# A change to a kernel

A Trainium2 kernel in Tile. Each change is traced through the code before it is run; then its result is given, and at the end why.

## The inputs

From the reference program:

~~~python
D_MODEL = 2048
BATCH = 1
SEQ = 256
DEPTH = 1
D_RNN = 2048
N_RNN_BLOCKS = 8
RNN_BLOCK = D_RNN // N_RNN_BLOCKS
CONV_WIDTH = 4
LRU_C = 8.0
N_Q_HEADS = 32
N_KV_HEADS = 4
HEAD_DIM = 64
Q_GROUP = N_Q_HEADS // N_KV_HEADS
WINDOW = 128
ATTN_BLOCK = 128
ROPE_THETA = 10000.0
D_FF = 4 * D_MODEL
RMS_EPS = 1e-6
NEG_INF = -1e30
IN_SPLITS = (D_RNN, D_RNN, N_Q_HEADS * HEAD_DIM, N_KV_HEADS * HEAD_DIM, N_KV_HEADS * HEAD_DIM, D_MODEL, D_MODEL)
IN_OFFSETS = tuple(int(o) for o in np.cumsum(IN_SPLITS)[:-1])
D_IN = int(sum(IN_SPLITS))
kernel_name = "hybrid_rglru_swa_sink_gated_block"
_drawn_inputs = setup_inputs
def setup_inputs(seed: int = 0) -> dict:
    key = jax.random.key(seed)
    ks = jax.random.split(key, 20)
    f32 = jnp.float32
    L = DEPTH
    def nrm(k, shape, scale):
        return jax.random.normal(k, shape, f32) * scale
    def gain(k):
        return 1.0 + 0.05 * jax.random.normal(k, (L, D_MODEL), f32)
    x = jax.random.normal(ks[0], (BATCH, SEQ, D_MODEL), f32)
    positions = jnp.broadcast_to(jnp.arange(SEQ, dtype=jnp.int32)[None, :], (BATCH, SEQ))
    u = jax.random.uniform(ks[9], (L, D_RNN), f32, 0.9, 0.999)
    a0 = u ** (1.0 / LRU_C)
    lru_lambda = jnp.log(a0) - jnp.log1p(-a0)
    return {
        "x": x,
        "positions": positions,
        "norm_mix_pre": gain(ks[1]),
        "w_in": nrm(ks[2], (L, D_MODEL, D_IN), D_MODEL ** -0.5),
        "conv_w": nrm(ks[3], (L, CONV_WIDTH, D_RNN), CONV_WIDTH ** -0.5),
        "conv_b": nrm(ks[4], (L, D_RNN), 0.01),
        "w_rg_a": nrm(ks[5], (L, N_RNN_BLOCKS, RNN_BLOCK, RNN_BLOCK), RNN_BLOCK ** -0.5),
        "b_rg_a": nrm(ks[6], (L, D_RNN), 0.01),
        "w_rg_x": nrm(ks[7], (L, N_RNN_BLOCKS, RNN_BLOCK, RNN_BLOCK), RNN_BLOCK ** -0.5),
        "b_rg_x": nrm(ks[8], (L, D_RNN), 0.01),
        "lru_lambda": lru_lambda,
        "attn_sinks": nrm(ks[10], (L, N_Q_HEADS), 0.5),
        "w_rnn_proj": nrm(ks[11], (L, D_RNN, D_MODEL), D_RNN ** -0.5),
        "w_attn_proj": nrm(ks[12], (L, N_Q_HEADS * HEAD_DIM, D_MODEL), (N_Q_HEADS * HEAD_DIM) ** -0.5),
        "w_out": nrm(ks[13], (L, D_MODEL, D_MODEL), D_MODEL ** -0.5),
        "norm_mix_post": gain(ks[14]),
        "norm_mlp_pre": gain(ks[15]),
        "w_mlp_up": nrm(ks[16], (L, D_MODEL, D_FF), D_MODEL ** -0.5),
        "w_mlp_down": nrm(ks[17], (L, D_FF, D_MODEL), D_FF ** -0.5),
        "norm_mlp_post": gain(ks[18]),
    }
def setup_inputs(seed=0):
    import zlib
    import numpy as np
    out = dict(_drawn_inputs(seed))
    spreads = {}
    factors = {'b_rg_a': 40.888, 'b_rg_x': 23.429, 'attn_sinks': 3.938}
    for name, (base, spread) in spreads.items():
        noise = np.random.default_rng([zlib.crc32(name.encode()), seed]).standard_normal(out[name].shape)
        drawn = base * np.exp(spread * noise) if base else spread * noise
        out[name] = __import__('jax').numpy.asarray(drawn.astype(out[name].dtype))
    for name, factor in factors.items():
        out[name] = (out[name] * factor).astype(out[name].dtype)
    return out
~~~

## The kernel

This version passes the check below.

~~~python
import numpy as np
import concourse.bass as bass
import concourse.tile as tile
from concourse import mybir
from concourse.masks import make_identity
F32 = mybir.dt.float32
F32R = mybir.dt.float32r
I32 = mybir.dt.int32
AF = mybir.ActivationFunctionType
ALU = mybir.AluOpType
AX = mybir.AxisListType
P = 128
D = 2048
S = 256
TB = 2
KT = 16
NH, NKV, HD = 32, 4, 64
DFF = 8192
EPS = 1e-6
NEG = -1e30
TWO_PI = 6.283185307179586476925286766559
WRAW, WHALF, T2 = 2, 5, 10
def two_pi_parts():
    parts, lsb, rest = [], 2.0 ** -3, TWO_PI
    for _ in range(7):
        c = float(np.floor(rest / lsb) * lsb)
        parts.append(c)
        rest -= c
        lsb *= 2.0 ** -6
    return parts
class Stream:
    def __init__(self, nc, pool, chunks):
        self.nc, self.pool, self.chunks = nc, pool, chunks
        self.raw, self.parts = {}, {}
        self.loaded = self.split = 0
        self.at = 0
    def load_to(self, n):
        while self.loaded < min(n, len(self.chunks)):
            t = self.pool.tile([P, 2048], F32, tag="wraw", bufs=WRAW, name=f"wraw{self.loaded}")
            self.nc.sync.dma_start(t, self.chunks[self.loaded])
            self.raw[self.loaded] = t
            self.loaded += 1
    def split_to(self, n):
        while self.split < min(n, 2 * len(self.chunks)):
            j = self.split
            self.load_to(j // 2 + 1)
            src = self.raw[j // 2][:, (j % 2) * 1024 : (j % 2) * 1024 + 1024]
            hi = self.pool.tile([P, 1024], F32R, tag="whi", bufs=WHALF, name=f"whi{j}")
            lo = self.pool.tile([P, 1024], F32R, tag="wlo", bufs=WHALF, name=f"wlo{j}")
            self.nc.scalar.copy(hi, src)
            self.nc.vector.tensor_tensor(lo, src, hi.bitcast(F32), ALU.subtract)
            self.parts[j] = (hi, lo)
            self.split += 1
    def half(self):
        j = self.at
        self.at += 1
        self.load_to(j // 2 + WRAW + 1)
        self.split_to(j + WHALF)
        return self.parts.pop(j)
def layer(tc, x, pos_t, pos_row, inv_freq, vecs, sinks, gains, w_kv, w_q, w_xy, w_rg, w_g, w_rp, w_ap, w_out,
          w_up, w_dn, out):
    nc = tc.nc
    from contextlib import ExitStack
    ctx = ExitStack()
    enter = ctx.enter_context
    const = enter(tc.tile_pool(name="const", bufs=1))
    big = enter(tc.tile_pool(name="big", bufs=12))
    wpool = enter(tc.tile_pool(name="w", bufs=2))
    psa = enter(tc.tile_pool(name="psa", bufs=2, space=bass.MemoryType.PSUM))
    mm = nc.tensor.matmul
    chunks = [w_kv[i] for i in range(4)]
    for g in range(NKV):
        chunks += [w_q[4 * g + i] for i in range(4)]
        chunks += [w_g[16 + 4 * g + i] for i in range(4)]
    def xy_chunks(m):
        return [w_xy[4 * m + i] for i in range(4)] + [w_xy[16 + 4 * m + i] for i in range(4)]
    chunks += xy_chunks(0)
    chunks += [w_ap[i] for i in range(16)]
    for m in range(1, 4):
        chunks += [w_rg[m - 1]] + xy_chunks(m)
    chunks += [w_g[0], w_g[1], w_rg[3], w_g[2], w_g[3]]
    for p in range(8):
        chunks += [w_rp[2 * p], w_rp[2 * p + 1]]
        if p < 6:
            chunks += [w_g[2 * p + 4], w_g[2 * p + 5]]
    chunks += [w_out[i] for i in range(16)]
    for f in range(2):
        chunks += [w_up[32 * f + i] for i in range(32)]
        for n in range(2):
            chunks += [w_dn[(2 * f + n) * 16 + i] for i in range(16)]
    ws = Stream(nc, wpool, chunks)
    def unit(name, dt=F32R):
        return big.tile([P, 4, 2, S], dt, tag="U8", name=name)
    def units(name):
        return [unit(f"{name}{i}") for i in range(4)]
    def bank(pool, name):
        return pool.tile([P, 512], F32, tag=pool.name, name=name)
    waiting = []
    def pump(n=1):
        for _ in range(n):
            while waiting:
                try:
                    next(waiting[0])
                    break
                except StopIteration:
                    waiting.pop(0)
    def a_tile(dst, acts):
        for half in range(2):
            hi, lo = ws.half()
            for k in range(8):
                kt = half * 8 + k
                a = acts[kt // 4][:, kt % 4]
                c = slice(k * P, k * P + P)
                mm(dst, hi[:, c], a[:, 0, :], start=kt == 0, stop=False)
                mm(dst, hi[:, c], a[:, 1, :], start=False, stop=False)
                mm(dst, lo[:, c], a[:, 0, :], start=False, stop=kt == KT - 1)
            pump()
    def b_step(banks, acts, kt, hi, lo, last, tbs=(0, 1)):
        a = acts[kt // 4][:, kt % 4]
        first = kt == 0
        nb = len(banks[0])
        for tb in tbs:
            t = slice(tb * P, tb * P + P)
            for n in range(nb):
                mm(banks[tb][n], a[:, 0, t], hi[:, n * 512 : n * 512 + 512], start=first, stop=False)
            for n in range(nb):
                mm(banks[tb][n], a[:, 0, t], lo[:, n * 512 : n * 512 + 512], start=False, stop=False)
            for n in range(nb):
                mm(banks[tb][n], a[:, 1, t], hi[:, n * 512 : n * 512 + 512], start=False, stop=last)
    def b_pass512(acts, name):
        banks = [[bank(psb, f"{name}{tb}")] for tb in range(TB)]
        for j in range(8):
            hi, lo = ws.half()
            for i in range(2):
                c = slice(i * 512, i * 512 + 512)
                b_step(banks, acts, 2 * j + i, hi[:, c], lo[:, c], 2 * j + i == KT - 1)
            if j % 2:
                pump()
        return [b[0] for b in banks]
    def transpose_split(nat, dst, ident):
        for tb in range(TB):
            t = slice(tb * P, tb * P + P)
            for q in range(4):
                ps = bank(psm, "ptr")
                for i in range(4):
                    nc.tensor.transpose(ps[:, i * P : i * P + P], nat(tb, 4 * q + i), ident)
                p3 = ps.rearrange("p (a b) -> p a b", a=4)
                hi = dst[q][:, :, 0, t]
                nc.scalar.copy(hi, p3)
                nc.vector.tensor_tensor(dst[q][:, :, 1, t], p3, hi.bitcast(F32), ALU.subtract)
    ctx1 = ExitStack()
    pa = ctx1.enter_context(tc.tile_pool(name="pa", bufs=1))
    psb = ctx1.enter_context(tc.tile_pool(name="psb", bufs=2, space=bass.MemoryType.PSUM))
    psm = ctx1.enter_context(tc.tile_pool(name="psm", bufs=4, space=bass.MemoryType.PSUM))
    def flat(t):
        return t.rearrange("p a b c -> p (a b c)")
    x_nat = [flat(unit(f"x{tb}", F32)) for tb in range(TB)]
    gain, junk = flat(unit("gain", F32)), flat(unit("junk", F32))
    x_v = x.rearrange("(t p) d -> t p d", p=P)
    for tb in range(TB):
        nc.sync.dma_start(x_nat[tb], x_v[tb])
    nc.sync.dma_start(gain, gains[0].partition_broadcast(P))
    ws.load_to(WRAW)
    ident = const.tile([P, P], F32, name="ident")
    make_identity(nc, ident)
    eps = const.tile([P, 1], F32, name="eps")
    nc.vector.memset(eps, EPS)
    st = const.tile([P, 32], F32, name="st")
    pos_i = pa.tile([P, TB], I32, name="pos_i")
    nc.sync.dma_start(pos_i, pos_t)
    ifr = pa.tile([P, 32], F32, name="ifr")
    nc.sync.dma_start(ifr, inv_freq.partition_broadcast(P))
    sink = pa.tile([P, NH], F32, name="sink")
    nc.sync.dma_start(sink, sinks.partition_broadcast(P))
    vec = pa.tile([P, 8, KT], F32, name="vec")
    nc.sync.dma_start(vec, vecs.rearrange("p (a b) -> p a b", a=8))
    for tb in range(TB):
        nc.scalar.activation(junk, x_nat[tb], AF.Square, accum_out=st[:, tb : tb + 1])
        nc.scalar.activation(st[:, 2 + tb : 3 + tb], st[:, tb : tb + 1], AF.Sqrt, bias=eps, scale=1.0 / D)
        nc.vector.reciprocal(st[:, 4 + tb : 5 + tb], st[:, 2 + tb : 3 + tb])
        for q in range(4):
            c = slice(q * 512, q * 512 + 512)
            nc.vector.scalar_tensor_tensor(x_nat[tb][:, c], x_nat[tb][:, c], st[:, 4 + tb : 5 + tb], gain[:, c],
                                           ALU.mult, ALU.mult)
    hT = units("hT")
    transpose_split(lambda tb, k: x_nat[tb][:, k * P : k * P + P], hT, ident)
    mask1 = pa.tile([P, S], F32, name="mask1")
    nc.gpsimd.memset(mask1, 0.0)
    nc.gpsimd.affine_select(out=mask1, in_=mask1, compare_op=ALU.is_gt, fill=NEG, base=0, pattern=[[1, S]],
                            channel_multiplier=-1)
    nc.gpsimd.affine_select(out=mask1, in_=mask1, compare_op=ALU.is_ge, fill=NEG, base=P, pattern=[[-1, S]],
                            channel_multiplier=1)
    mask0 = mask1[:, P:S]
    def small(name, shape, dt=F32):
        return pa.tile(shape, dt, name=name)
    posf = small("posf", [P, TB])
    nc.vector.tensor_copy(posf, pos_i)
    ang = small("ang", [P, TB, 32])
    for tb in range(TB):
        nc.vector.tensor_scalar(ang[:, tb, :], ifr, posf[:, tb : tb + 1], None, ALU.mult)
    turns = small("turns", [P, TB, 32])
    nc.vector.tensor_scalar(turns, ang, 1.0 / TWO_PI, None, ALU.mult)
    nc.vector.tensor_scalar(turns, turns, 12582912.0, 12582912.0, ALU.add, ALU.subtract)
    for part in two_pi_parts():
        nc.vector.scalar_tensor_tensor(ang, turns, -part, ang, ALU.mult, ALU.add)
    nc.vector.tensor_scalar(ang, ang, 3.1415925, -3.1415925, ALU.min, ALU.max)
    sn = small("sn", [P, TB, 32])
    nc.scalar.activation(sn, ang, AF.Sin)
    cc = small("cc", [P, TB, 2, 32])
    ss = small("ss", [P, TB, 2, 32])
    hs = small("hs", [P, TB, 32])
    nc.scalar.activation(hs, ang, AF.Sin, scale=0.5)
    nc.vector.tensor_tensor(hs, hs, hs, ALU.mult)
    for i in range(2):
        nc.vector.tensor_scalar(cc[:, :, i, :], hs, -2.0, 1.0, ALU.mult, ALU.add)
        nc.vector.tensor_scalar(ss[:, :, i, :], sn, 1.0 - 2.0 * i, None, ALU.mult)
    def t2(name, dt=F32):
        return pa.tile([P, 512], dt, tag="t2", bufs=T2, name=name)
    def rope(ps, tb, heads, dsts):
        a, b = t2("ra"), t2("rb")
        n = heads * HD
        p3 = ps.rearrange("p (h d) -> p h d", h=heads)
        a3 = a[:, :n].rearrange("p (h d) -> p h d", h=heads)
        b3 = b[:, :n].rearrange("p (h d) -> p h d", h=heads)
        c3 = cc[:, tb].rearrange("p a b -> p (a b)").unsqueeze(1).to_broadcast([P, heads, HD])
        s3 = ss[:, tb].rearrange("p a b -> p (a b)").unsqueeze(1).to_broadcast([P, heads, HD])
        nc.vector.tensor_tensor(a3, p3, c3, ALU.mult)
        nc.vector.tensor_tensor(b3, p3, s3, ALU.mult)
        for d in dsts:
            nc.vector.tensor_tensor(d[:, :, 0:32], a3[:, :, 0:32], b3[:, :, 32:64], ALU.add)
            nc.vector.tensor_tensor(d[:, :, 32:64], a3[:, :, 32:64], b3[:, :, 0:32], ALU.add)
    v_sb = pa.tile([P, TB, 256], F32, name="v_sb")
    kT = pa.tile([P, NKV, S], F32, name="kT")
    def keys_values(banks):
        for tb in range(TB):
            nc.scalar.copy(v_sb[:, tb, :], banks[tb][:, 256:512])
            k2 = t2("k2")
            k4 = k2.rearrange("p (g c d) -> p g c d", g=NKV, c=2)
            rope(banks[tb][:, 0:256], tb, NKV, [k4[:, :, 0, :], k4[:, :, 1, :]])
            yield
            ps = bank(psm, "pk")
            for g in range(NKV):
                nc.tensor.transpose(ps[:, g * P : g * P + P], k2[:, g * P : g * P + P], ident)
            nc.scalar.copy(kT[:, :, tb * P : tb * P + P], ps.rearrange("p (g t) -> p g t", g=NKV))
            yield
    yatt = []
    def attention(g, banks):
        qT = pa.tile([P, 4, S], F32, tag="qT", bufs=2, name=f"qT{g}")
        for tb in range(TB):
            qr = t2("qr")
            rope(banks[tb], tb, 8, [qr.rearrange("p (h d) -> p h d", h=8)])
            yield
            ps = bank(psm, "pq")
            for i in range(4):
                nc.tensor.transpose(ps[:, i * P : i * P + P], qr[:, i * P : i * P + P], ident)
            nc.scalar.copy(qT[:, :, tb * P : tb * P + P], ps.rearrange("p (g t) -> p g t", g=4))
        yatt.append(unit(f"yatt{g}"))
        for tb in range(TB):
            yield
            nk = 1 + tb
            w = P * nk
            per = 512 // w
            room = flat(unit("s", F32)).rearrange("p (n c) -> p n c", c=512)
            if tb:
                room_p = flat(unit("pT", F32)).rearrange("p (n c) -> p n c", c=512)
            else:
                room_p = room[:, 2:4, :]
            stat = pa.tile([P, 4, 8], F32, tag="stat", bufs=3, name="stat")
            sk = sink[:, 8 * g : 8 * g + 8]
            tiles = []
            for par in range(2):
                r0 = par * HD
                for j in range(4 // per):
                    ps = bank(psm, "sc")
                    for i in range(per):
                        h = j * per + i
                        mm(ps[:, i * w : i * w + w], qT[r0 : r0 + HD, h, tb * P : tb * P + P],
                           kT[r0 : r0 + HD, g, 0:w], start=True, stop=True)
                    at = par * 4 + j * per
                    s3 = room[:, at // per, :].rearrange("p (h k) -> p h k", h=per)
                    mk = (mask1 if tb else mask0).unsqueeze(1).to_broadcast([P, per, w])
                    nc.vector.scalar_tensor_tensor(s3, ps.rearrange("p (h k) -> p h k", h=per), HD ** -0.5, mk,
                                                   ALU.mult, ALU.add)
                    nc.vector.tensor_reduce(stat[:, 0, at : at + per], s3, AX.X, ALU.max)
                    tiles.append((s3, at))
                if tb:
                    yield
            nc.vector.tensor_tensor(stat[:, 0, :], stat[:, 0, :], sk, ALU.max)
            nc.vector.tensor_scalar(stat[:, 1, :], stat[:, 0, :], -1.0, None, ALU.mult)
            nc.vector.tensor_tensor(stat[:, 2, :], sk, stat[:, 1, :], ALU.add)
            nc.scalar.activation(stat[:, 2, :], stat[:, 2, :], AF.Exp)
            for s3, at in tiles:
                for i in range(per):
                    c = slice(at + i, at + i + 1)
                    nc.scalar.activation(s3[:, i, :], s3[:, i, :], AF.Exp, bias=stat[:, 1, c],
                                         accum_out=stat[:, 3, c])
            nc.vector.tensor_tensor(stat[:, 2, :], stat[:, 2, :], stat[:, 3, :], ALU.add)
            nc.vector.reciprocal(stat[:, 2, :], stat[:, 2, :])
            for s3, at in tiles:
                nc.vector.tensor_tensor(s3, s3, stat[:, 2, at : at + per].unsqueeze(2).to_broadcast([P, per, w]),
                                        ALU.mult)
            yield
            pT = {}
            for par in range(2):
                for kb in range(nk):
                    ps = bank(psm, "pt")
                    for h in range(4):
                        s3, at = tiles[par * (4 // per) + h // per]
                        nc.tensor.transpose(ps[:, h * P : h * P + P], s3[:, h % per, kb * P : kb * P + P], ident)
                    t = room_p[:, par * nk + kb, :]
                    nc.scalar.copy(t, ps)
                    pT[par, kb] = t
            yield
            po = bank(psm, "po")
            for kb in range(nk):
                for par in range(2):
                    mm(po[par * HD : par * HD + HD, :], v_sb[:, kb, g * HD : g * HD + HD], pT[par, kb],
                       start=kb == 0, stop=kb == nk - 1)
            p3 = po.rearrange("p (h t) -> p h t", h=4)
            hi = yatt[g][:, :, 0, tb * P : tb * P + P]
            nc.scalar.copy(hi, p3)
            nc.vector.tensor_tensor(yatt[g][:, :, 1, tb * P : tb * P + P], p3, hi.bitcast(F32), ALU.subtract)
    waiting.append(keys_values(b_pass512(hT, "kv")))
    def wide(t):
        return t.rearrange("p (f t) -> p f t", f=2)
    m1 = []
    for g in range(NKV):
        waiting.append(attention(g, b_pass512(hT, f"q{g}")))
        m1.append(pa.tile([P, 4, S], F32, tag="m1", bufs=4, name=f"m1{g}"))
        for i in range(2):
            pg = bank(psa, "pga")
            for f in range(2):
                a_tile(wide(pg)[:, f, :], hT)
            nc.scalar.activation(m1[g][:, 2 * i : 2 * i + 2, :], wide(pg), AF.Tanh, scale=0.5)
    lam = vec[:, 7, :]
    spa = small("spa", [P, KT])
    spe = small("spe", [P, KT])
    spy = small("spy", [P, KT])
    spq = small("spq", [P, KT])
    cpos = small("cpos", [P, KT])
    cneg = small("cneg", [P, KT])
    bh = small("bh", [P, 2, KT])
    nc.vector.tensor_scalar(spa, lam, -1.0, None, ALU.mult)
    nc.vector.tensor_tensor(spe, spa, lam, ALU.min)
    nc.scalar.activation(spe, spe, AF.Exp)
    nc.vector.tensor_scalar(spy, spe, 2.0, None, ALU.add)
    nc.vector.reciprocal(spy, spy)
    nc.vector.tensor_tensor(spy, spy, spe, ALU.mult)
    nc.vector.tensor_tensor(spe, spy, spy, ALU.mult)
    nc.vector.tensor_scalar(spq, spe, 1.0 / 15.0, None, ALU.mult)
    for k in (13.0, 11.0, 9.0, 7.0, 5.0, 3.0):
        nc.vector.scalar_tensor_tensor(spq, spq, 1.0 / k, spe, ALU.add, ALU.mult)
    nc.vector.scalar_tensor_tensor(spq, spq, 1.0, spy, ALU.add, ALU.mult)
    nc.vector.tensor_scalar(spa, spa, 0.0, 4.0, ALU.max, ALU.mult)
    nc.vector.scalar_tensor_tensor(cpos, spq, 8.0, spa, ALU.mult, ALU.add)
    nc.vector.tensor_scalar(cneg, cpos, -1.0, None, ALU.mult)
    nc.vector.tensor_scalar(bh, vec[:, 5:7, :], 0.5, None, ALU.mult)
    rst_i = small("rst_i", [P, S], I32)
    nc.sync.dma_start(rst_i, pos_row.partition_broadcast(P))
    rst = small("rst", [P, S])
    keep = small("keep", [P, S])
    nc.vector.tensor_copy(rst, rst_i)
    nc.vector.tensor_scalar(keep, rst, 0.0, None, ALU.not_equal)
    nc.vector.tensor_scalar(rst, rst, 0.0, None, ALU.is_equal)
    yrnn = []
    rnn = {}
    GC = 0.044715
    GS = 0.7978845608028654
    def conv(n, xc):
        px = bank(psa, "px")
        p3 = wide(px)
        for f in range(2):
            a_tile(p3[:, f, :], hT)
        x3 = wide(xc)
        for f in range(2):
            c = 2 * n + f
            nc.scalar.activation(x3[:, f, :], p3[:, f, :], AF.Identity, bias=vec[:, 4, c : c + 1],
                                 scale=vec[:, 3, c : c + 1])
            for back in (1, 2, 3):
                nc.vector.scalar_tensor_tensor(x3[:, f, back:], p3[:, f, : S - back],
                                               vec[:, 3 - back, c : c + 1], x3[:, f, back:], ALU.mult, ALU.add)
        xs = pa.tile([P, 2, 2, S], F32R, tag="xs", bufs=2, name="xs")
        nc.scalar.copy(xs[:, :, 0, :], x3)
        nc.vector.tensor_tensor(xs[:, :, 1, :], x3, xs[:, :, 0, :].bitcast(F32), ALU.subtract)
        rnn[n] = [xc, xs]
    def gelu(n, th):
        py = bank(psa, "py")
        for f in range(2):
            a_tile(wide(py)[:, f, :], hT)
        u = t2("u")
        nc.scalar.activation(u, py, AF.Square)
        nc.vector.scalar_tensor_tensor(u, u, 1.0 / GC, py, ALU.add, ALU.mult)
        nc.scalar.activation(th, u, AF.Tanh, scale=GS * GC)
        nc.vector.scalar_tensor_tensor(th, th, 1.0, py, ALU.add, ALU.mult)
        rnn[n].append(th)
    def gates(m):
        hold = []
        for n in (2 * m, 2 * m + 1):
            hi, lo = ws.half()
            xc, xs, th = rnn.pop(n)
            room = flat(unit("room", F32))
            ga, gx, a, s = [room[:, i * 512 : i * 512 + 512] for i in range(4)]
            for gate, g in enumerate((ga, gx)):
                pg = bank(psa, "pg")
                for f in range(2):
                    for k in range(2):
                        c0 = (gate * 2 + k) * 256 + f * P
                        c = slice(c0, c0 + P)
                        dst = wide(pg)[:, f, :]
                        mm(dst, hi[:, c], xs[:, k, 0, :], start=k == 0, stop=False)
                        mm(dst, hi[:, c], xs[:, k, 1, :], start=False, stop=False)
                        mm(dst, lo[:, c], xs[:, k, 0, :], start=False, stop=k == 1)
                for f in range(2):
                    ch = 2 * n + f
                    nc.scalar.activation(wide(g)[:, f, :], wide(pg)[:, f, :], AF.Tanh,
                                         bias=bh[:, gate, ch : ch + 1], scale=0.5)
            for f in range(2):
                ch = 2 * n + f
                nc.scalar.activation(wide(a)[:, f, :], wide(ga)[:, f, :], AF.Exp, bias=cneg[:, ch : ch + 1],
                                     scale=cneg[:, ch : ch + 1])
                nc.scalar.activation(wide(s)[:, f, :], wide(ga)[:, f, :], AF.Tanh, bias=cpos[:, ch : ch + 1],
                                     scale=cpos[:, ch : ch + 1])
            bc = [P, 2, S]
            nc.vector.tensor_tensor(wide(a), wide(a), keep.unsqueeze(1).to_broadcast(bc), ALU.mult)
            nc.vector.tensor_tensor(wide(s), wide(s), rst.unsqueeze(1).to_broadcast(bc), ALU.max)
            nc.scalar.activation(ga, a, AF.Square)
            nc.vector.scalar_tensor_tensor(s, ga, 1.0, s, ALU.add, ALU.mult)
            nc.vector.scalar_tensor_tensor(gx, gx, 1.0, xc, ALU.add, ALU.mult)
            hold.append((n, a, gx, s, th, ga))
        for n, a, gx, s, th, h in hold:
            nc.scalar.activation(s, s, AF.Sqrt, scale=0.25)
        y = unit(f"yrnn{m}")
        yrnn.append(y)
        for n, a, gx, s, th, h in hold:
            nc.vector.tensor_tensor(gx, gx, s, ALU.mult)
            for f in range(2):
                c = slice(f * S, f * S + S)
                nc.vector.tensor_tensor_scan(h[:, c], a[:, c], gx[:, c], 0.0, ALU.mult, ALU.add)
            nc.vector.scalar_tensor_tensor(th, th, 0.5, h, ALU.mult, ALU.mult)
            e = 2 * (n % 2)
            hi = y[:, e : e + 2, 0, :]
            nc.scalar.copy(hi, wide(th))
            nc.vector.tensor_tensor(y[:, e : e + 2, 1, :], wide(th), hi.bitcast(F32), ALU.subtract)
    def recur(m):
        room = flat(unit("xct", F32)).rearrange("p (n c) -> p n c", c=512)
        for i in range(2):
            conv(2 * m + i, room[:, i, :])
        for i in range(2):
            gelu(2 * m + i, room[:, 2 + i, :])
    recur(0)
    pump(99)
    for p in range(8):
        pp = bank(psa, "pp")
        for f in range(2):
            a_tile(wide(pp)[:, f, :], yatt)
        m = m1[p // 2][:, 2 * (p % 2) : 2 * (p % 2) + 2, :]
        nc.vector.scalar_tensor_tensor(m, m, 1.0, wide(pp), ALU.add, ALU.mult)
    for m in range(1, 4):
        gates(m - 1)
        recur(m)
    def g_rnn():
        pg = bank(psa, "pg2")
        for f in range(2):
            a_tile(wide(pg)[:, f, :], hT)
        g = t2("g2")
        nc.scalar.activation(g, pg, AF.Tanh, scale=0.5)
        return g
    ahead = [g_rnn()]
    gates(3)
    ahead.append(g_rnn())
    mixT = units("mixT")
    for p in range(8):
        pp = bank(psa, "pp")
        for f in range(2):
            a_tile(wide(pp)[:, f, :], yrnn)
        g = ahead.pop(0)
        if p < 6:
            ahead.append(g_rnn())
        nc.vector.scalar_tensor_tensor(g, g, 1.0, pp, ALU.add, ALU.mult)
        e = 2 * (p % 2)
        nc.vector.tensor_tensor(wide(g), wide(g), m1[p // 2][:, e : e + 2, :], ALU.add)
        hi = mixT[p // 2][:, e : e + 2, 0, :]
        nc.scalar.activation(hi, wide(g), AF.Copy, scale=0.5)
        nc.vector.scalar_tensor_tensor(mixT[p // 2][:, e : e + 2, 1, :], wide(g), 0.5, hi.bitcast(F32), ALU.mult,
                                       ALU.subtract)
    ctx1.close()
    ctx2 = ExitStack()
    pb = ctx2.enter_context(tc.tile_pool(name="pb", bufs=1))
    psb = ctx2.enter_context(tc.tile_pool(name="psb2", bufs=4, space=bass.MemoryType.PSUM))
    psm = ctx2.enter_context(tc.tile_pool(name="psm2", bufs=2, space=bass.MemoryType.PSUM))
    x1 = pb.tile([P, TB, D], F32, tag="s16", bufs=2, name="x1")
    o = pb.tile([P, TB, D], F32, tag="s16", bufs=2, name="o")
    for tb in range(TB):
        nc.sync.dma_start(x1[:, tb, :], x_v[tb])
    gp = pb.tile([P, D], F32, tag="gn", bufs=2, name="gp")
    nc.sync.dma_start(gp, gains[1].partition_broadcast(P))
    g2 = pb.tile([P, D], F32, tag="gn", bufs=2, name="g2")
    nc.sync.dma_start(g2, gains[2].partition_broadcast(P))
    sq = const.tile([P, 4, TB, 4], F32, name="sqs")
    def u2(name):
        return pb.tile([P, 512], F32, tag="u2", bufs=4, name=name)
    def rms(tb, k):
        a = st[:, 8 * k + 2 * tb : 8 * k + 2 * tb + 1]
        b = st[:, 8 * k + 2 * tb + 1 : 8 * k + 2 * tb + 2]
        nc.vector.tensor_reduce(a, sq[:, k, tb, :], AX.X, ALU.add)
        nc.scalar.activation(b, a, AF.Sqrt, bias=eps, scale=1.0 / D)
        nc.vector.reciprocal(a, b)
        return a
    for n in range(2):
        banks = [[bank(psb, f"o{tb}{i}") for i in range(2)] for tb in range(TB)]
        for kt in range(KT):
            hi, lo = ws.half()
            b_step(banks, mixT, kt, hi, lo, kt == KT - 1)
        for tb in range(TB):
            for i in range(2):
                q = 2 * n + i
                c = slice(q * 512, q * 512 + 512)
                nc.scalar.activation(u2("j"), banks[tb][i], AF.Square, accum_out=sq[:, 1, tb, q : q + 1])
                nc.vector.tensor_tensor(o[:, tb, c], banks[tb][i], gp[:, c], ALU.mult)
    for tb in range(TB):
        r = rms(tb, 1)
        for q in range(4):
            c = slice(q * 512, q * 512 + 512)
            nc.vector.scalar_tensor_tensor(x1[:, tb, c], o[:, tb, c], r, x1[:, tb, c], ALU.mult, ALU.add)
            nc.scalar.activation(u2("j"), x1[:, tb, c], AF.Square, accum_out=sq[:, 2, tb, q : q + 1])
        r = rms(tb, 2)
        for q in range(4):
            c = slice(q * 512, q * 512 + 512)
            nc.vector.scalar_tensor_tensor(o[:, tb, c], x1[:, tb, c], r, g2[:, c], ALU.mult, ALU.mult)
    h2T = units("h2T")
    transpose_split(lambda tb, k: o[:, tb, k * P : k * P + P], h2T, ident)
    acc = pb.tile([P, TB, D], F32, tag="s16", bufs=2, name="acc")
    g3 = pb.tile([P, D], F32, tag="gn", bufs=2, name="g3")
    nc.sync.dma_start(g3, gains[3].partition_broadcast(P))
    for f in range(2):
        uT = [unit(f"uT{f}{i}") for i in range(8)]
        for p in range(16):
            pu = bank(psa, "pu")
            for i in range(2):
                a_tile(wide(pu)[:, i, :], h2T)
            u = u2("u")
            nc.scalar.activation(u, pu, AF.Relu)
            nc.vector.tensor_tensor(u, u, u, ALU.mult)
            dst = uT[p // 2][:, 2 * (p % 2) : 2 * (p % 2) + 2]
            nc.scalar.copy(dst[:, :, 0, :], wide(u))
            nc.vector.tensor_tensor(dst[:, :, 1, :], wide(u), dst[:, :, 0, :].bitcast(F32), ALU.subtract)
        for n in range(2):
            banks = [[bank(psb, f"d{tb}{i}") for i in range(2)] for tb in range(TB)]
            for kt in range(32):
                hi, lo = ws.half()
                b_step(banks, uT, kt, hi, lo, kt == 31)
            for tb in range(TB):
                for i in range(2):
                    q = 2 * n + i
                    c = slice(q * 512, q * 512 + 512)
                    if f == 0:
                        nc.scalar.copy(acc[:, tb, c], banks[tb][i])
                    else:
                        nc.vector.tensor_tensor(acc[:, tb, c], banks[tb][i], acc[:, tb, c], ALU.add)
                        nc.scalar.activation(u2("j"), acc[:, tb, c], AF.Square, accum_out=sq[:, 3, tb, q : q + 1])
                        nc.vector.tensor_tensor(acc[:, tb, c], acc[:, tb, c], g3[:, c], ALU.mult)
    o_v = out.rearrange("(t p) d -> t p d", p=P)
    for tb in range(TB):
        r = rms(tb, 3)
        for q in range(4):
            c = slice(q * 512, q * 512 + 512)
            nc.vector.scalar_tensor_tensor(x1[:, tb, c], acc[:, tb, c], r, x1[:, tb, c], ALU.mult, ALU.add)
            nc.sync.dma_start(o_v[tb][:, c], x1[:, tb, c])
    ctx2.close()
    ctx.close()
def lay_out(inp):
    def a_type(w):
        k, n = w.shape
        return np.ascontiguousarray(w.reshape(KT, P, n // P, P).transpose(2, 1, 0, 3)).reshape(n // P, P, 2048)
    def b_type(w, cols):
        k, n = w.shape
        per = 2048 // cols
        t = w.reshape(k // (per * P), per, P, n // cols, cols).transpose(3, 0, 2, 1, 4)
        return np.ascontiguousarray(t).reshape(-1, P, 2048)
    def per_channel(v):
        return v.reshape(KT, P).T
    g = lambda name: np.asarray(inp[name])[0]
    w_in = g("w_in")
    xr, yr, q, kv, gg = np.split(w_in, (2048, 4096, 6144, 6656), axis=1)
    rg = np.stack([g("w_rg_a"), g("w_rg_x")])
    rg = rg.reshape(2, 4, 2, 2, P, 256).transpose(1, 4, 2, 0, 3, 5)
    conv = g("conv_w")
    vecs = [per_channel(conv[k]) for k in range(4)]
    vecs += [per_channel(g(n)) for n in ("conv_b", "b_rg_a", "b_rg_x", "lru_lambda")]
    w_dn = g("w_mlp_down")
    pos = np.asarray(inp["positions"]).reshape(TB, P)
    return {
        "x": np.asarray(inp["x"]).reshape(S, D),
        "pos_t": pos.T,
        "pos_row": pos.reshape(S),
        "inv_freq": (10000.0 ** (-np.arange(0, HD, 2, dtype=np.float64) / HD)).astype(np.float32),
        "vecs": np.concatenate(vecs, axis=1),
        "sinks": g("attn_sinks").reshape(NKV, 4, 2).transpose(0, 2, 1).reshape(NH),
        "gains": np.stack([g(n) for n in ("norm_mix_pre", "norm_mix_post", "norm_mlp_pre", "norm_mlp_post")]),
        "w_kv": b_type(kv, 512),
        "w_q": b_type(q, 512),
        "w_xy": a_type(np.concatenate([xr, yr], axis=1)),
        "w_rg": np.ascontiguousarray(rg).reshape(4, P, 2048),
        "w_g": a_type(gg),
        "w_rp": a_type(g("w_rnn_proj")),
        "w_ap": a_type(g("w_attn_proj")),
        "w_out": b_type(g("w_out"), 1024),
        "w_up": a_type(g("w_mlp_up")),
        "w_dn": np.concatenate([b_type(w_dn[:4096], 1024), b_type(w_dn[4096:], 1024)]),
    }
def kernel(**inputs):
    import concourse.bacc as bacc
    from concourse.bass_utils import run_bass_kernel_spmd
    arrays = {f"in_{n}": np.ascontiguousarray(a) for n, a in lay_out(inputs).items()}
    nc = bacc.Bacc("TRN2", target_bir_lowering=False, num_devices=1, dynamic_dma_scratch_size=1024)
    args = [nc.dram_tensor(n, a.shape, mybir.dt.from_np(a.dtype), kind="ExternalInput").ap()
            for n, a in arrays.items()]
    args.append(nc.dram_tensor("out_0", (S, D), F32, kind="ExternalOutput").ap())
    with tile.TileContext(nc) as tc:
        layer(tc, *args)
    r = run_bass_kernel_spmd(nc, [arrays], core_ids=[0])
    return r.results[0]["out_0"].reshape(1, S, D)
~~~

## The check

Each version is built for the chip and then run in the instruction-level simulator with its race detector on. The run must end, and the outputs must be finite and agree with the reference within bounds. A version can fail by a data race, a semaphore race, a deadlock, NaN or inf, wrong values, a read of memory that it has not written, or a refusal by the build. The simulator fills memory that was never written with NaN and refuses most reads of bytes that still belong to an earlier tile. Tile gives a tile its slot at its first write; tiles of one tag take their slots in the order in which the code first writes them, while other ready work may be reordered; a deadlock over slots is found when the kernel is built. The race detector takes semaphore waits and drains, with what follows from them, as order. Queue order serves between TensorE's matmuls and transposes, except in the row-tile case below; on another engine it does not order a compute instruction's write after an earlier compute instruction's read, whatever the distance. It also counts as data races, when nothing orders them, two engines on one PSUM bank and 32-partition quadrant, reads included; two matmuls from different row tiles of one tiling mode into one bank and quadrant; and two Pool instructions in which different Q7 cores both read or both write the same 16 partitions, the cores being counted from each operand's start partition. A wait on an engine's compute instruction covers its earlier compute instructions. Most reads of SBUF or PSUM bytes last written under another tensor's name are refused, padding included.

## Change 1, to the kernel above

~~~diff
--- before.py
+++ after.py
@@ -19,7 +19,7 @@
 EPS = 1e-6
 NEG = -1e30
 TWO_PI = 6.283185307179586476925286766559
-WRAW, WHALF, T2 = 2, 5, 10
+WRAW, WHALF, T2, HELD, KV_HELD = 2, 6, 8, 4, 4
 def two_pi_parts():
     parts, lsb, rest = [], 2.0 ** -3, TWO_PI
     for _ in range(7):
@@ -48,15 +48,21 @@
             hi = self.pool.tile([P, 1024], F32R, tag="whi", bufs=WHALF, name=f"whi{j}")
             lo = self.pool.tile([P, 1024], F32R, tag="wlo", bufs=WHALF, name=f"wlo{j}")
             self.nc.scalar.copy(hi, src)
-            self.nc.vector.tensor_tensor(lo, src, hi.bitcast(F32), ALU.subtract)
+            eng = self.nc.gpsimd if j in FIRST_POOL else self.nc.vector
+            eng.tensor_tensor(lo, src, hi.bitcast(F32), ALU.subtract)
             self.parts[j] = (hi, lo)
             self.split += 1
-    def half(self):
+    def ahead(self, j):
+        self.load_to(j // 2 + WRAW + 1)
+        self.split_to(j + WHALF)
+    def half(self, run_ahead=True):
         j = self.at
         self.at += 1
-        self.load_to(j // 2 + WRAW + 1)
-        self.split_to(j + WHALF)
+        if run_ahead:
+            self.ahead(j)
         return self.parts.pop(j)
+PRIO = 300
+FIRST_POOL = (1, 3, 5, 7)
 def layer(tc, x, pos_t, pos_row, inv_freq, vecs, sinks, gains, w_kv, w_q, w_xy, w_rg, w_g, w_rp, w_ap, w_out,
           w_up, w_dn, out):
     nc = tc.nc
@@ -118,7 +124,7 @@
     def b_step(banks, acts, kt, hi, lo, last, tbs=(0, 1)):
         a = acts[kt // 4][:, kt % 4]
         first = kt == 0
-        nb = len(banks[0])
+        nb = len(banks[tbs[0]])
         for tb in tbs:
             t = slice(tb * P, tb * P + P)
             for n in range(nb):
@@ -137,17 +143,16 @@
             if j % 2:
                 pump()
         return [b[0] for b in banks]
-    def transpose_split(nat, dst, ident):
-        for tb in range(TB):
-            t = slice(tb * P, tb * P + P)
-            for q in range(4):
-                ps = bank(psm, "ptr")
-                for i in range(4):
-                    nc.tensor.transpose(ps[:, i * P : i * P + P], nat(tb, 4 * q + i), ident)
-                p3 = ps.rearrange("p (a b) -> p a b", a=4)
-                hi = dst[q][:, :, 0, t]
-                nc.scalar.copy(hi, p3)
-                nc.vector.tensor_tensor(dst[q][:, :, 1, t], p3, hi.bitcast(F32), ALU.subtract)
+    def transpose_split(nat, dst, tb, q, pool):
+        t = slice(tb * P, tb * P + P)
+        ps = bank(pool, "ptr")
+        for i in range(4):
+            k = 4 * q + i
+            nc.tensor.transpose(ps[:, i * P : i * P + P], nat[:, k * P : k * P + P], ident)
+        p3 = ps.rearrange("p (a b) -> p a b", a=4)
+        hi = dst[q][:, :, 0, t]
+        nc.scalar.copy(hi, p3)
+        nc.vector.tensor_tensor(dst[q][:, :, 1, t], p3, hi.bitcast(F32), ALU.subtract)
     ctx1 = ExitStack()
     pa = ctx1.enter_context(tc.tile_pool(name="pa", bufs=1))
     psb = ctx1.enter_context(tc.tile_pool(name="psb", bufs=2, space=bass.MemoryType.PSUM))
@@ -155,17 +160,62 @@
     def flat(t):
         return t.rearrange("p a b c -> p (a b c)")
     x_nat = [flat(unit(f"x{tb}", F32)) for tb in range(TB)]
-    gain, junk = flat(unit("gain", F32)), flat(unit("junk", F32))
     x_v = x.rearrange("(t p) d -> t p d", p=P)
-    for tb in range(TB):
-        nc.sync.dma_start(x_nat[tb], x_v[tb])
-    nc.sync.dma_start(gain, gains[0].partition_broadcast(P))
+    gain = flat(unit("gain", F32))[0:1, :]
+    nc.scalar.dma_start(gain, gains[0:1])
+    def quarter(q):
+        return slice(q * 512, q * 512 + 512)
+    for q in range(4):
+        nc.sync.dma_start(x_nat[0][:, quarter(q)], x_v[0][:, quarter(q)])
+    ws.load_to(1)
+    for q in range(4):
+        nc.sync.dma_start(x_nat[1][:, quarter(q)], x_v[1][:, quarter(q)])
     ws.load_to(WRAW)
     ident = const.tile([P, P], F32, name="ident")
-    make_identity(nc, ident)
     eps = const.tile([P, 1], F32, name="eps")
     nc.vector.memset(eps, EPS)
     st = const.tile([P, 32], F32, name="st")
+    sq = const.tile([P, 4, TB, 4], F32, name="sqs")
+    ones = const.tile([P, P], F32, name="ones")
+    nc.vector.memset(ones, 1.0)
+    make_identity(nc, ident)
+    nc.scalar.activation(st[:, 31:32], eps, AF.Sqrt)
+    order = {}
+    def rms(tb, k):
+        a = st[:, 4 * k + 2 * tb : 4 * k + 2 * tb + 1]
+        b = st[:, 4 * k + 2 * tb + 1 : 4 * k + 2 * tb + 2]
+        nc.vector.tensor_reduce(a, sq[:, k, tb, :], AX.X, ALU.add)
+        i1 = nc.scalar.activation(b, a, AF.Sqrt, bias=eps, scale=1.0 / D)
+        i2 = nc.vector.reciprocal(a, b)
+        order[k, tb] = i1.ins, i2.ins
+        return a
+    def t2(name, dt=F32):
+        return pa.tile([P, 512], dt, tag="t2", bufs=T2, name=name)
+    gain_b = []
+    for q in range(4):
+        gain_b.append(bank(psm if q % 2 else psa, "gain_b"))
+        mm(gain_b[q], ones[0:1, :], gain[:, quarter(q)], start=True, stop=True)
+    hT = units("hT")
+    for tb in range(TB):
+        for q in range(4):
+            nc.scalar.activation(t2("j"), x_nat[tb][:, quarter(q)], AF.Square, accum_out=sq[:, 0, tb, q : q + 1])
+        r = rms(tb, 0)
+        for q in range(4):
+            c = quarter(q)
+            nc.vector.scalar_tensor_tensor(x_nat[tb][:, c], x_nat[tb][:, c], r, gain_b[q], ALU.mult, ALU.mult)
+            transpose_split(x_nat[tb], hT, tb, q, psm)
+    kv = [[bank(psb, f"kv{tb}")] for tb in range(TB)]
+    held = [ws.half() for j in range(KV_HELD)]
+    for tb in range(TB):
+        for j, (hi, lo) in enumerate(held):
+            for i in range(2):
+                c = slice(i * 512, i * 512 + 512)
+                b_step(kv, hT, 2 * j + i, hi[:, c], lo[:, c], False, (tb,))
+    for j in range(KV_HELD, 8):
+        hi, lo = ws.half()
+        for i in range(2):
+            c = slice(i * 512, i * 512 + 512)
+            b_step(kv, hT, 2 * j + i, hi[:, c], lo[:, c], 2 * j + i == KT - 1)
     pos_i = pa.tile([P, TB], I32, name="pos_i")
     nc.sync.dma_start(pos_i, pos_t)
     ifr = pa.tile([P, 32], F32, name="ifr")
@@ -174,16 +224,6 @@
     nc.sync.dma_start(sink, sinks.partition_broadcast(P))
     vec = pa.tile([P, 8, KT], F32, name="vec")
     nc.sync.dma_start(vec, vecs.rearrange("p (a b) -> p a b", a=8))
-    for tb in range(TB):
-        nc.scalar.activation(junk, x_nat[tb], AF.Square, accum_out=st[:, tb : tb + 1])
-        nc.scalar.activation(st[:, 2 + tb : 3 + tb], st[:, tb : tb + 1], AF.Sqrt, bias=eps, scale=1.0 / D)
-        nc.vector.reciprocal(st[:, 4 + tb : 5 + tb], st[:, 2 + tb : 3 + tb])
-        for q in range(4):
-            c = slice(q * 512, q * 512 + 512)
-            nc.vector.scalar_tensor_tensor(x_nat[tb][:, c], x_nat[tb][:, c], st[:, 4 + tb : 5 + tb], gain[:, c],
-                                           ALU.mult, ALU.mult)
-    hT = units("hT")
-    transpose_split(lambda tb, k: x_nat[tb][:, k * P : k * P + P], hT, ident)
     mask1 = pa.tile([P, S], F32, name="mask1")
     nc.gpsimd.memset(mask1, 0.0)
     nc.gpsimd.affine_select(out=mask1, in_=mask1, compare_op=ALU.is_gt, fill=NEG, base=0, pattern=[[1, S]],
@@ -214,8 +254,6 @@
     for i in range(2):
         nc.vector.tensor_scalar(cc[:, :, i, :], hs, -2.0, 1.0, ALU.mult, ALU.add)
         nc.vector.tensor_scalar(ss[:, :, i, :], sn, 1.0 - 2.0 * i, None, ALU.mult)
-    def t2(name, dt=F32):
-        return pa.tile([P, 512], dt, tag="t2", bufs=T2, name=name)
     def rope(ps, tb, heads, dsts):
         a, b = t2("ra"), t2("rb")
         n = heads * HD
@@ -320,7 +358,7 @@
             hi = yatt[g][:, :, 0, tb * P : tb * P + P]
             nc.scalar.copy(hi, p3)
             nc.vector.tensor_tensor(yatt[g][:, :, 1, tb * P : tb * P + P], p3, hi.bitcast(F32), ALU.subtract)
-    waiting.append(keys_values(b_pass512(hT, "kv")))
+    waiting.append(keys_values([b[0] for b in kv]))
     def wide(t):
         return t.rearrange("p (f t) -> p f t", f=2)
     m1 = []
@@ -355,7 +393,7 @@
     nc.vector.scalar_tensor_tensor(cpos, spq, 8.0, spa, ALU.mult, ALU.add)
     nc.vector.tensor_scalar(cneg, cpos, -1.0, None, ALU.mult)
     nc.vector.tensor_scalar(bh, vec[:, 5:7, :], 0.5, None, ALU.mult)
-    rst_i = small("rst_i", [P, S], I32)
+    rst_i = t2("rst_i", I32)[:, 0:S]
     nc.sync.dma_start(rst_i, pos_row.partition_broadcast(P))
     rst = small("rst", [P, S])
     keep = small("keep", [P, S])
@@ -401,7 +439,7 @@
             room = flat(unit("room", F32))
             ga, gx, a, s = [room[:, i * 512 : i * 512 + 512] for i in range(4)]
             for gate, g in enumerate((ga, gx)):
-                pg = bank(psa, "pg")
+                pg = bank(psm, "pg")
                 for f in range(2):
                     for k in range(2):
                         c0 = (gate * 2 + k) * 256 + f * P
@@ -489,49 +527,83 @@
     psb = ctx2.enter_context(tc.tile_pool(name="psb2", bufs=4, space=bass.MemoryType.PSUM))
     psm = ctx2.enter_context(tc.tile_pool(name="psm2", bufs=2, space=bass.MemoryType.PSUM))
     x1 = pb.tile([P, TB, D], F32, tag="s16", bufs=2, name="x1")
-    o = pb.tile([P, TB, D], F32, tag="s16", bufs=2, name="o")
+    og = pb.tile([P, TB, D], F32, tag="s16", bufs=2, name="og")
     for tb in range(TB):
         nc.sync.dma_start(x1[:, tb, :], x_v[tb])
     gp = pb.tile([P, D], F32, tag="gn", bufs=2, name="gp")
     nc.sync.dma_start(gp, gains[1].partition_broadcast(P))
-    g2 = pb.tile([P, D], F32, tag="gn", bufs=2, name="g2")
+    g2 = flat(unit("g2", F32))
     nc.sync.dma_start(g2, gains[2].partition_broadcast(P))
-    sq = const.tile([P, 4, TB, 4], F32, name="sqs")
     def u2(name):
         return pb.tile([P, 512], F32, tag="u2", bufs=4, name=name)
-    def rms(tb, k):
-        a = st[:, 8 * k + 2 * tb : 8 * k + 2 * tb + 1]
-        b = st[:, 8 * k + 2 * tb + 1 : 8 * k + 2 * tb + 2]
-        nc.vector.tensor_reduce(a, sq[:, k, tb, :], AX.X, ALU.add)
-        nc.scalar.activation(b, a, AF.Sqrt, bias=eps, scale=1.0 / D)
-        nc.vector.reciprocal(a, b)
-        return a
-    for n in range(2):
-        banks = [[bank(psb, f"o{tb}{i}") for i in range(2)] for tb in range(TB)]
-        for kt in range(KT):
+    def b_pass1024(acts, n_kt, name, finish):
+        banks = [[bank(psb, f"{name}{tb}{i}") for i in range(2)] for tb in range(TB)]
+        for kt in range(n_kt - HELD):
             hi, lo = ws.half()
-            b_step(banks, mixT, kt, hi, lo, kt == KT - 1)
+            b_step(banks, acts, kt, hi, lo, False)
+        held = [(kt,) + ws.half(False) for kt in range(n_kt - HELD, n_kt)]
         for tb in range(TB):
             for i in range(2):
-                q = 2 * n + i
-                c = slice(q * 512, q * 512 + 512)
-                nc.scalar.activation(u2("j"), banks[tb][i], AF.Square, accum_out=sq[:, 1, tb, q : q + 1])
-                nc.vector.tensor_tensor(o[:, tb, c], banks[tb][i], gp[:, c], ALU.mult)
+                for kt, hi, lo in held:
+                    c = quarter(i)
+                    b_step({tb: [banks[tb][i]]}, acts, kt, hi[:, c], lo[:, c], kt == n_kt - 1, (tb,))
+            finish(tb, banks[tb])
+        ws.ahead(ws.at - 1)
+    gpg2 = flat(unit("gpg2", F32))
+    nc.gpsimd.tensor_tensor(gpg2, gp, g2, ALU.mult)
+    xg = [flat(unit(f"xg{tb}", F32)) for tb in range(TB)]
+    h2 = [flat(unit(f"h2{tb}", F32)) for tb in range(TB)]
     for tb in range(TB):
-        r = rms(tb, 1)
-        for q in range(4):
-            c = slice(q * 512, q * 512 + 512)
-            nc.vector.scalar_tensor_tensor(x1[:, tb, c], o[:, tb, c], r, x1[:, tb, c], ALU.mult, ALU.add)
-            nc.scalar.activation(u2("j"), x1[:, tb, c], AF.Square, accum_out=sq[:, 2, tb, q : q + 1])
-        r = rms(tb, 2)
-        for q in range(4):
-            c = slice(q * 512, q * 512 + 512)
-            nc.vector.scalar_tensor_tensor(o[:, tb, c], x1[:, tb, c], r, g2[:, c], ALU.mult, ALU.mult)
+        nc.gpsimd.tensor_tensor(xg[tb], x1[:, tb, :], g2, ALU.mult)
+    r1 = []
+    late = []
     h2T = units("h2T")
-    transpose_split(lambda tb, k: o[:, tb, k * P : k * P + P], h2T, ident)
+    def finish(n, tb, banks):
+        for i in range(2):
+            q = 2 * n + i
+            c = quarter(q)
+            nc.scalar.activation(u2("j"), banks[i], AF.Square, accum_out=sq[:, 1, tb, q : q + 1])
+            nc.vector.tensor_tensor(h2[tb][:, c], banks[i], gpg2[:, c], ALU.mult)
+        if n == 0 and tb == 0:
+            nc.scalar.activation(st[:, 31:32], sq[:, 1, 0, 0:1], AF.Sqrt)
+        if n == 1:
+            r1.append(rms(tb, 1))
+            for q in range(4):
+                c = quarter(q)
+                eng = nc.gpsimd if q % 2 else nc.vector
+                eng.scalar_tensor_tensor(h2[tb][:, c], h2[tb][:, c], r1[tb], xg[tb][:, c], ALU.mult, ALU.add)
+            for q in range(4):
+                transpose_split(h2[tb], h2T, tb, q, psa if q % 2 else psm)
+        for i in range(2):
+            late.append((tb, quarter(2 * n + i), banks[i]))
+    def finish_first(n, tb, banks):
+        with tc.high_priority(PRIO):
+            finish(n, tb, banks)
+    def finish_late():
+        for tb, c, b in late:
+            nc.vector.tensor_tensor(og[:, tb, c], b, gp[:, c], ALU.mult)
+        late.clear()
+    for n in range(2):
+        b_pass1024(mixT, KT, f"o{n}", lambda tb, banks: finish_first(n, tb, banks))
+        if n == 0:
+            finish_late()
+    with tc.issue_after(order[1, 1][0]), tc.issue_after(order[1, 1][1]):
+        finish_late()
+        pr = bank(psm, "pr")
+        for tb in range(TB):
+            for q in range(4):
+                c = quarter(q)
+                nc.gpsimd.scalar_tensor_tensor(x1[:, tb, c], og[:, tb, c], r1[tb], x1[:, tb, c], ALU.mult, ALU.add)
+                nc.scalar.activation(u2("j"), x1[:, tb, c], AF.Square, accum_out=sq[:, 2, tb, q : q + 1])
+            dg = u2("dg")[:, 0:P]
+            nc.vector.tensor_scalar(dg, ident, rms(tb, 2), None, ALU.mult)
+            mm(pr[:, tb * P : tb * P + P], ones, dg, start=True, stop=True)
+    r2 = pb.tile([P, S], F32, name="r2")
+    nc.scalar.copy(r2, pr[:, 0:S])
     acc = pb.tile([P, TB, D], F32, tag="s16", bufs=2, name="acc")
     g3 = pb.tile([P, D], F32, tag="gn", bufs=2, name="g3")
     nc.sync.dma_start(g3, gains[3].partition_broadcast(P))
+    o_v = out.rearrange("(t p) d -> t p d", p=P)
     for f in range(2):
         uT = [unit(f"uT{f}{i}") for i in range(8)]
         for p in range(16):
@@ -539,33 +611,32 @@
             for i in range(2):
                 a_tile(wide(pu)[:, i, :], h2T)
             u = u2("u")
-            nc.scalar.activation(u, pu, AF.Relu)
-            nc.vector.tensor_tensor(u, u, u, ALU.mult)
+            nc.vector.scalar_tensor_tensor(wide(u), wide(pu), 0.0, r2.unsqueeze(1).to_broadcast([P, 2, S]), ALU.max,
+                                           ALU.mult)
+            nc.scalar.activation(u, u, AF.Square)
             dst = uT[p // 2][:, 2 * (p % 2) : 2 * (p % 2) + 2]
             nc.scalar.copy(dst[:, :, 0, :], wide(u))
             nc.vector.tensor_tensor(dst[:, :, 1, :], wide(u), dst[:, :, 0, :].bitcast(F32), ALU.subtract)
         for n in range(2):
-            banks = [[bank(psb, f"d{tb}{i}") for i in range(2)] for tb in range(TB)]
-            for kt in range(32):
-                hi, lo = ws.half()
-                b_step(banks, uT, kt, hi, lo, kt == 31)
-            for tb in range(TB):
+            def finish(tb, banks):
                 for i in range(2):
                     q = 2 * n + i
-                    c = slice(q * 512, q * 512 + 512)
+                    c = quarter(q)
                     if f == 0:
-                        nc.scalar.copy(acc[:, tb, c], banks[tb][i])
-                    else:
-                        nc.vector.tensor_tensor(acc[:, tb, c], banks[tb][i], acc[:, tb, c], ALU.add)
-                        nc.scalar.activation(u2("j"), acc[:, tb, c], AF.Square, accum_out=sq[:, 3, tb, q : q + 1])
-                        nc.vector.tensor_tensor(acc[:, tb, c], acc[:, tb, c], g3[:, c], ALU.mult)
-    o_v = out.rearrange("(t p) d -> t p d", p=P)
-    for tb in range(TB):
-        r = rms(tb, 3)
-        for q in range(4):
-            c = slice(q * 512, q * 512 + 512)
-            nc.vector.scalar_tensor_tensor(x1[:, tb, c], acc[:, tb, c], r, x1[:, tb, c], ALU.mult, ALU.add)
-            nc.sync.dma_start(o_v[tb][:, c], x1[:, tb, c])
+                        nc.scalar.copy(acc[:, tb, c], banks[i])
+                        continue
+                    nc.vector.tensor_tensor(acc[:, tb, c], banks[i], acc[:, tb, c], ALU.add)
+                    nc.scalar.activation(u2("j"), acc[:, tb, c], AF.Square, accum_out=sq[:, 3, tb, q : q + 1])
+                    eng = nc.gpsimd if i else nc.vector
+                    eng.tensor_tensor(acc[:, tb, c], acc[:, tb, c], g3[:, c], ALU.mult)
+                if f and n:
+                    r = rms(tb, 3)
+                    for q in range(4):
+                        c = quarter(q)
+                        nc.vector.scalar_tensor_tensor(x1[:, tb, c], acc[:, tb, c], r, x1[:, tb, c], ALU.mult,
+                                                       ALU.add)
+                        (nc.scalar if q % 2 else nc.sync).dma_start(o_v[tb][:, c], x1[:, tb, c])
+            b_pass1024(uT, 32, f"d{n}", finish)
     ctx2.close()
     ctx.close()
 def lay_out(inp):
~~~

### Trace

1. Hunks in order.
- Constants: WHALF 5→6, T2 10→8, HELD and KV_HELD 4.
- `Stream`: some `lo` subtractions go to gpsimd; `ahead` is separated from `half`.
- `b_step`: `nb` comes from `tbs[0]`. `transpose_split` does one (tb, q).
- Start: `gain` is one row, broadcast by matmul into `gain_b` banks (psa, psm). `sq`, `rms` and `t2` move up, `ones` is new, and the kv pass is unrolled with four held halves.
- `rst_i` becomes a t2 tile; `pg` moves to psm.
- ctx2: `og`, U8 tiles g2, gpg2, xg, h2, h2T; `b_pass1024`, `finish`, `late`, `issue_after`, `pr`, `r2`.
- MLP: r2 is applied before the square; the output work moves into `finish`.

2. Space, since WHALF adds 8192 B per partition. big: 12×8192 = 98304. w: 2×8192 + 12×4096 = 65536. const: 512+32+128+128+512 = 1312. pa: t2 16384, m1 16384, qT 8192, xs 8192, kT 4096, v_sb 2048, mask1/rst/keep 3072, vec/cc/ss 1536, ang/turns/sn/hs 1024, the rest (pos_i, posf, ifr, sink, stat, sp*, c*, bh) about 1216; sum 62144. The total is 227296 B. The Trainium skill gives 224 KiB active = 229376 B less descriptor scratch, which the kernel sets to 1024: 228352 B. It fits by roughly 1,000 B. In ctx2, pb holds 32768+16384+8192+1024 = 58368, below pa. PSUM is 2+2+4 and 2+4+2 banks.

3. Kv pass: does `held = [ws.half() for j in range(KV_HELD)]` lock up? half(3) runs `split_to(9)`, so parts 0..8 are traced while six slots exist. Part 6 needs the slot of part 0, whose matmuls are traced later. Those matmuls need hi0/lo0 and hT, and neither depends on part 6. hT needs x, gain_b and `rms`, all earlier. Parts 0..5 are first written in order, then the matmuls on part 0 for tb=0 and tb=1 can run and free its slot. Raw chunk 4 needs chunk 2, whose halves 4 and 5 have slots. Later ready work may be reordered past the waiting copy, so there is no cycle. Part 7 on gpsimd follows the same chain.

4. Held halves in `b_pass1024`. The last ordinary kt is n_kt-5, odd, at stream index 2c+1; `split_to(2c+7)` has made parts through 2c+6. `half(False)` pops 2c+2..2c+5, all present. `ws.ahead(ws.at - 1)` with at-1 = 2c+5 then loads chunk c+4 (slot of c+2, fully split) and splits through 2c+10; chunk c+5 takes the slot of c+3 after part 2c+7. All held matmuls are traced before. The next pass asks for 2c+6, present. At the stream's end `min` bounds both loops.

5. Accumulation groups. In kv, tb=0 runs kt 0..7 with start at kt 0, then tb=1 likewise, then kt 8..15 for both with stop at 15. In `b_pass1024`, `b_step({tb: [banks[tb][i]]}, ...)` gives nb = 1, columns `quarter(i)`, and stop at n_kt-1 on the right bank. Each open group has its own bank.

6. Gain broadcast. `mm(gain_b[q], ones[0:1, :], gain[:, quarter(q)], start=True, stop=True)` has K=1 and 512 columns, one bank. Row 0 alone is written by the DMA and row 0 alone is read. `ones` is memset first. The four banks hold psa 2 and psm 2, leaving psm 2 for `ptr`, which the copies release. The vector op has one PSUM tensor, which the Trainium skill allows.

7. U8 slots in ctx2. First writes run mixT0..3, g2, gpg2, xg0, xg1, h20, h21, h2T0..3: 14 tiles for 12 slots. g2 can start once hT goes after the last `g_rnn`. At finish(1, 0), g2 is free after xg1, so live are mixT 4, gpg2, xg 2, h2 2 = 9, leaving three slots for h2T0..2. Does h2T3 wait for mixT, which tb=1 still reads? The held kt are 12..15, which read `acts[3]` only; mixT0..2 were last read at kt 11. Three more slots are free. uT needs eight beside h2T's four, and the rest are dead by then.

8. Other tags. s16: x1, og, then acc after og's Pool readers. gn: gp, g3. t2: `rst_i` is released by the two copies producing rst and keep; at most a few t2 tiles live at once under eight. psb2: the n=1 banks need `finish_late()` after n=0, traced before them. psm2: pr follows the transposes.

9. Values. h2 = o·gp·g2·r1 + x·g2, which is x1_new·g2. `dg` is ident times r2 by partition, and `ones`ᵀ@dg puts r2[t] in column t of every row, matching `wide(pu)` with tokens on the free dimension. r2 > 0, so max(pu,0)·r2 squared equals the former result. The two groups in `pr` use disjoint, completed columns; the second start clears bits, not data, so `pr[:, 0:S]` is whole. `sq[:, 2]` is filled by four quarters per tb before `rms(tb, 2)`, and `sq[:, 3]` by n=0 and n=1 of f=1.

10. `rms` columns: 4k+2tb+1 reaches 15; column 31 is only a table-warming write of initialised inputs. `order[1, 1]` exists once finish(1,1) has run, before `issue_after`; its edges point forward on ACT and DVE, and nothing before rms(1,1) needs the block. n=0's late work lies outside it. `lambda` reads n in its own iteration; the later `finish` definition replaces the name after its last old use.

11. Races. In `finish` ACT and DVE read one bank: Tile serialises same-bank pairs, and later `late` reads are tracked too. Pool never touches PSUM: gpg2, xg, h2 quarters, x1, acc, `lo` are SBUF. All Pool operands start at partition 0, so cores keep their own 16 partitions. The fused updates of DVE and Pool write disjoint quarters of h2 and Tile adds the waits for their readers. All two-input DVE operands start in quadrant 0.

12. Legality of `nc.gpsimd.scalar_tensor_tensor` with a [P,1] scalar and of a Pool subtract into F32R: the Trainium skill does not say for these forms; nothing printed shows a refusal. `tc.high_priority` has no printed body either.

13. Forecast: no fault is established. The riskiest new access is the first write of h2T3 in finish(1, 0), closed by the held kt 12..15 reading only `acts[3]`; next is the margin of roughly 1,000 B. The remaining doubt is the Pool operand forms and the held kv halves. The version should pass.

Verdict before the run: it passes the check (chance of passing: 82 in 100).

### Result

The version was refused by the build.

~~~text
ValueError: I-8427: Engine Pool is invalid for TensorScalarPtr instruction. Must be DVE. A scalar_tensor_tensor runs only on the Vector engine (DVE), and the compiler refuses the program. Use nc.vector.scalar_tensor_tensor
  line 550, in b_pass1024: finish(tb, banks[tb])
  line 587, in <lambda>: b_pass1024(mixT, KT, f"o{n}", lambda tb, banks: finish_first(n, tb, banks))
  line 581, in finish_first: finish(n, tb, banks)
  line 574, in finish: eng.scalar_tensor_tensor(h2[tb][:, c], h2[tb][:, c], r1[tb], xg[tb][:, c], ALU.mult, ALU.add)
~~~

## Trying a fix

The message names an instruction that the build refuses on Pool: `scalar_tensor_tensor` must run on DVE. In `finish`, `eng = nc.gpsimd if q % 2 else nc.vector` sends q = 0 to the Vector engine and q = 1 to Pool, so line 574 is refused during the first call with n == 1, tb = 0. The change introduced that choice. Step 12 left this form's legality as a doubt. The same form stands in `nc.gpsimd.scalar_tensor_tensor(x1[:, tb, c], ...)` under `issue_after`, which would be refused next. Both need an engine that takes the fused multiply and add. `nc.vector` supplies it with the same operands and rounding, without splitting the expression. The Pool `tensor_tensor` calls are another instruction; those traced before line 574 were accepted and stay.

~~~diff
--- before.py
+++ after.py
@@ -571,6 +571,5 @@
             for q in range(4):
                 c = quarter(q)
-                eng = nc.gpsimd if q % 2 else nc.vector
-                eng.scalar_tensor_tensor(h2[tb][:, c], h2[tb][:, c], r1[tb], xg[tb][:, c], ALU.mult, ALU.add)
+                nc.vector.scalar_tensor_tensor(h2[tb][:, c], h2[tb][:, c], r1[tb], xg[tb][:, c], ALU.mult, ALU.add)
             for q in range(4):
                 transpose_split(h2[tb], h2T, tb, q, psa if q % 2 else psm)
@@ -594,5 +593,5 @@
             for q in range(4):
                 c = quarter(q)
-                nc.gpsimd.scalar_tensor_tensor(x1[:, tb, c], og[:, tb, c], r1[tb], x1[:, tb, c], ALU.mult, ALU.add)
+                nc.vector.scalar_tensor_tensor(x1[:, tb, c], og[:, tb, c], r1[tb], x1[:, tb, c], ALU.mult, ALU.add)
                 nc.scalar.activation(u2("j"), x1[:, tb, c], AF.Square, accum_out=sq[:, 2, tb, q : q + 1])
             dg = u2("dg")[:, 0:P]
~~~

Both Pool uses of the refused form are gone, and all operands are SBUF tiles starting at partition 0. No tile or slot is added. The `x1` updates now also fall under the DVE edge of `issue_after`, but nothing before rms(1,1) needs them, so no cycle arises. What remains is what the early refusal hid: the margin of roughly 1,000 B, slot scheduling with held halves, and races on the later Pool multiplies. None shows a fault on recount. Chance of passing: 83 in 100.

The patched version passed the check.

The message's rule covers both places, though it was raised only for the one in `finish`; the run shows that nothing the refusal hid fails the check. The patched version was not run on a chip. The patch cures the fault for the check. It gives up Pool's share of the `h2` and `x1` updates, while the Pool `tensor_tensor` work stays. A multiply on another engine followed by a Pool `tensor_tensor` add could keep some of that share. Neither hunk was tested alone.

## Why change 1 failed

The deciding rule comes from the build's message: this fused form has one legal engine, whatever its shapes or memory. Before the change the fused `x1` update was on `nc.vector`, and so was the scaling by `g2` that the new `h2` update replaces. The change would have issued twelve such instructions on Pool: four in `finish`, two odd quarters for each tb, and eight in the late block.

On a chip. The build refuses this version, so no program exists and nothing reaches a chip.

The trace in hindsight. Step 12 went wrong. It named `nc.gpsimd.scalar_tensor_tensor` with a [P,1] scalar and closed with "nothing printed shows a refusal". That took the absence of a rule for permission, and step 13 left the form as a remaining doubt while concluding, wrongly, that the version should pass.

The printed code gave reason to weigh it more. Every `scalar_tensor_tensor` in the earlier kernel is on `nc.vector`; the only operations written on `nc.gpsimd` there are `memset` and `affine_select`. That is not proof, but it made this new pair of engine and operation the riskiest edit, ahead of the `h2T3` slot that step 13 chose.

Step 12's other operand doubt, the Pool subtract into F32R, was unfounded for the check: `split_to` issues it for parts 1, 3, 5 and 7, and the patched version passes with it. That run also bears out the slot order of steps 3 and 7 and the fit in step 2, since the patch changed no tile.

Step 8 has a harmless slip: only `nc.vector.tensor_copy(rst, rst_i)` reads `rst_i`, since `keep` is made from `rst`. One reader releases that t2 tile, not two.

To carry over. When a change moves an instruction to Pool, check that exact operation on that engine, apart from memory and shapes: here a Pool `tensor_tensor` multiply or subtract builds, while a Pool `scalar_tensor_tensor` is refused. Leave the fused form on the Vector engine, or split it, for example into a multiply on another engine and a Pool `tensor_tensor` add.
